# A change to a kernel

A Trainium2 kernel in Tile for eight cores. Each change is traced through the code before it is run; then its result is given, and at the end why.

## The reference

~~~python
import math
import jax, jax.numpy as jnp
from jax import lax
import numpy as np
D_MODEL = 1024
BATCH = 1
SEQ = 512
DEPTH = 2
HEAD_DIM = 64
N_SLOTS = 8
DILATED_GROUPS = ((128, 1), (512, 4), (2048, 16))
N_GROUPS = len(DILATED_GROUPS)
HALF_SPAN = 64
BLK = 64
ATT_WIDTH = N_SLOTS * HEAD_DIM
QKV_WIDTH = N_GROUPS * 3 * ATT_WIDTH
ALIBI_MAX = 8.0
POOL_WINDOWS = (2, 4, 8, 16)
POOL_GROUP = 128
POOL_WIDTH = len(POOL_WINDOWS) * POOL_GROUP
IN_WIDTH = QKV_WIDTH + POOL_WIDTH + 2 * D_MODEL
D_FF = -(-8 * D_MODEL // (3 * 256)) * 256
ALPHA = (2 * DEPTH) ** 0.25
BETA = (8 * DEPTH) ** -0.25
LN_EPS = 1e-5
N_MOD = 6
kernel_name = "hybrid_dilated_attn_pool_deepnorm_adaln"
def layer_norm(x, g=None, b=None):
    xf = x.astype(jnp.float32)
    mu = jnp.mean(xf, axis=-1, keepdims=True)
    var = jnp.mean(jnp.square(xf - mu), axis=-1, keepdims=True)
    y = (xf - mu) * lax.rsqrt(var + LN_EPS)
    if g is not None:
        y = y * g.astype(jnp.float32) + b.astype(jnp.float32)
    return y.astype(x.dtype)
def alibi_slopes():
    n = N_GROUPS * N_SLOTS
    i = jnp.arange(1, n + 1, dtype=jnp.float32)
    return jnp.exp2(-ALIBI_MAX * i / n).reshape(N_GROUPS, N_SLOTS)
def dilated_band_attention(q, k, v, rate, slopes):
    B, S, H, Dh = q.shape
    L = S // rate
    nb = -(-L // BLK)
    Lp = nb * BLK
    def phases(t):
        t = t.reshape(B, L, rate, H, Dh).transpose(0, 2, 3, 1, 4).reshape(B * rate, H, L, Dh)
        return jnp.pad(t, ((0, 0), (0, 0), (0, Lp - L), (0, 0)))
    def windows(t):
        t = jnp.pad(t, ((0, 0), (0, 0), (BLK, BLK), (0, 0))).reshape(B * rate, H, nb + 2, BLK, Dh)
        return jnp.concatenate([t[:, :, :-2], t[:, :, 1:-1], t[:, :, 2:]], axis=3)
    qb = phases(q).reshape(B * rate, H, nb, BLK, Dh)
    kw = windows(phases(k))
    vw = windows(phases(v))
    scores = jnp.einsum('bhnqd,bhnkd->bhnqk', qb, kw).astype(jnp.float32) * (Dh ** -0.5)
    a = jnp.arange(BLK)[:, None]
    cidx = jnp.arange(3 * BLK)[None, :]
    rel = cidx - BLK - a
    kpos = (jnp.arange(nb)[:, None] - 1) * BLK + jnp.arange(3 * BLK)[None, :]
    valid = (jnp.abs(rel) <= HALF_SPAN)[None] & ((kpos >= 0) & (kpos < L))[:, None, :]
    dist = (rate * jnp.abs(rel)).astype(jnp.float32)
    scores = scores - slopes.astype(jnp.float32)[:, None, None, None] * dist[None, None]
    scores = jnp.where(valid, scores, -1e30)
    lse = jax.nn.logsumexp(scores, axis=-1)
    p = jnp.exp(scores - lse[..., None])
    out = jnp.einsum('bhnqk,bhnkd->bhnqd', p.astype(vw.dtype), vw)
    out = out.reshape(B * rate, H, Lp, Dh)[:, :, :L]
    out = out.reshape(B, rate, H, L, Dh).transpose(0, 3, 1, 2, 4).reshape(B, S, H, Dh)
    lse = lse.reshape(B * rate, H, Lp)[:, :, :L]
    lse = lse.reshape(B, rate, H, L).transpose(0, 3, 1, 2).reshape(B, S, H)
    return out, lse
def centred_pool_minus_identity(u, window):
    B, S, C = u.shape
    cs = jnp.concatenate([jnp.zeros((B, 1, C), jnp.float32),
                          jnp.cumsum(u.astype(jnp.float32), axis=1)], axis=1)
    t = jnp.arange(S)
    lo = jnp.clip(t - window // 2, 0, S)
    hi = jnp.clip(t + window // 2, 0, S)
    mean = (cs[:, hi] - cs[:, lo]) / (hi - lo).astype(jnp.float32)[None, :, None]
    return (mean - u.astype(jnp.float32)).astype(u.dtype)
def setup_float32(seed: int = 0) -> dict:
    key = jax.random.key(0)
    ks = jax.random.split(key, 20)
    f32 = jnp.float32
    nrm = lambda k, shape, s: jax.random.normal(k, shape, f32) * s
    L = DEPTH
    return {
        "x": nrm(ks[0], (BATCH, SEQ, D_MODEL), 1.0),
        "c": nrm(ks[1], (BATCH, D_MODEL), 1.0),
        "w_ada": nrm(ks[2], (L, D_MODEL, N_MOD * D_MODEL), 0.2 * D_MODEL ** -0.5),
        "b_ada": nrm(ks[3], (L, N_MOD * D_MODEL), 0.01),
        "w_in": nrm(ks[4], (L, D_MODEL, IN_WIDTH), D_MODEL ** -0.5),
        "w_pool_mix": nrm(ks[5], (L, len(POOL_WINDOWS), POOL_GROUP, POOL_GROUP), POOL_GROUP ** -0.5),
        "pool_scale": 1.0 + nrm(ks[6], (L, POOL_WIDTH), 0.1),
        "w_att_out": nrm(ks[7], (L, ATT_WIDTH, D_MODEL), ATT_WIDTH ** -0.5),
        "w_pool_out": nrm(ks[8], (L, POOL_WIDTH, D_MODEL), POOL_WIDTH ** -0.5),
        "w_o": nrm(ks[9], (L, D_MODEL, D_MODEL), BETA * D_MODEL ** -0.5),
        "ln1_g": 1.0 + nrm(ks[10], (L, D_MODEL), 0.05),
        "ln1_b": nrm(ks[11], (L, D_MODEL), 0.02),
        "w_ffn_in": nrm(ks[12], (L, D_MODEL, 2 * D_FF), D_MODEL ** -0.5),
        "w_ffn_out": nrm(ks[13], (L, D_FF, D_MODEL), BETA * D_FF ** -0.5),
        "ln2_g": 1.0 + nrm(ks[14], (L, D_MODEL), 0.05),
        "ln2_b": nrm(ks[15], (L, D_MODEL), 0.02),
    }
def reference_float32(x, c, w_ada, b_ada, w_in, w_pool_mix, pool_scale, w_att_out, w_pool_out, w_o,
              ln1_g, ln1_b, w_ffn_in, w_ffn_out, ln2_g, ln2_b):
    B, S, D = x.shape
    slopes = alibi_slopes()
    for l in range(DEPTH):
        mod = jax.nn.silu(c) @ w_ada[l] + b_ada[l]
        shift1, scale1, gate1, shift2, scale2, gate2 = [m[:, None, :] for m in jnp.split(mod, N_MOD, axis=-1)]
        h = layer_norm(x) * (1.0 + scale1) + shift1
        proj = h @ w_in[l]
        qkv = proj[..., :QKV_WIDTH].reshape(B, S, N_GROUPS, 3, N_SLOTS, HEAD_DIM)
        pool_in = proj[..., QKV_WIDTH:QKV_WIDTH + POOL_WIDTH]
        gate_att = proj[..., QKV_WIDTH + POOL_WIDTH:QKV_WIDTH + POOL_WIDTH + D]
        gate_pool = proj[..., QKV_WIDTH + POOL_WIDTH + D:]
        outs, lses = [], []
        for g, (_, rate) in enumerate(DILATED_GROUPS):
            o, s = dilated_band_attention(qkv[:, :, g, 0], qkv[:, :, g, 1], qkv[:, :, g, 2], rate, slopes[g])
            outs.append(o)
            lses.append(s)
        wts = jax.nn.softmax(jnp.stack(lses, axis=0), axis=0)
        att = jnp.sum(wts[..., None].astype(x.dtype) * jnp.stack(outs, axis=0), axis=0)
        y_att = att.reshape(B, S, ATT_WIDTH) @ w_att_out[l]
        pu = pool_in.reshape(B, S, len(POOL_WINDOWS), POOL_GROUP)
        pooled = jnp.stack([centred_pool_minus_identity(pu[:, :, i], w) for i, w in enumerate(POOL_WINDOWS)], axis=2)
        pooled = jnp.einsum('bsgc,gcd->bsgd', pooled, w_pool_mix[l]).reshape(B, S, POOL_WIDTH) * pool_scale[l]
        y_pool = pooled @ w_pool_out[l]
        merged = jax.nn.sigmoid(gate_att) * y_att + jax.nn.sigmoid(gate_pool) * y_pool
        mix_out = merged @ w_o[l]
        x = layer_norm(ALPHA * x + (1.0 + gate1) * mix_out, ln1_g[l], ln1_b[l])
        h2 = layer_norm(x) * (1.0 + scale2) + shift2
        a_, b_ = jnp.split(h2 @ w_ffn_in[l], 2, axis=-1)
        ffn_out = (jax.nn.silu(a_) * b_) @ w_ffn_out[l]
        x = layer_norm(ALPHA * x + (1.0 + gate2) * ffn_out, ln2_g[l], ln2_b[l])
    return x
_drawn_inputs = setup_float32
def setup_float32(seed=0):
    import zlib
    import numpy as np
    out = dict(_drawn_inputs(seed))
    spreads = {}
    factors = {'b_ada': 6.908}
    for name, (base, spread) in spreads.items():
        noise = np.random.default_rng([zlib.crc32(name.encode()), seed]).standard_normal(out[name].shape)
        drawn = base * np.exp(spread * noise) if base else spread * noise
        out[name] = __import__('jax').numpy.asarray(drawn.astype(out[name].dtype))
    for name, factor in factors.items():
        out[name] = (out[name] * factor).astype(out[name].dtype)
    return out
def setup_inputs():
    return {k: jnp.asarray(v).astype(jnp.bfloat16) for k, v in setup_float32(0).items()}
def reference(**inputs):
    out = reference_float32(**{k: v.astype(jnp.float32) for k, v in inputs.items()})
    return jax.tree.map(lambda v: v.astype(jnp.bfloat16), out)
~~~

## The kernel

This version passes the check below. Parts that the changes do not touch are left out, as marked.

~~~python
import contextlib
import itertools
import numpy as np
import ml_dtypes
import concourse.bass as bass
import concourse.tile as tile
from concourse import mybir
BF = mybir.dt.bfloat16
F32 = mybir.dt.float32
ALU = mybir.AluOpType
AF = mybir.ActivationFunctionType
AX = mybir.AxisListType
# ... lines 13 to 15 left out
D = 1024
# ... lines 17 to 31 left out
def _tables():
# ... lines 33 to 36 left out
    for ph in range(4):
# ... lines 38 to 45 left out
        for i, (a, pk) in enumerate(nat):
# ... lines 47 to 61 left out
    for wi, w in enumerate(WINDOWS):
# ... lines 63 to 69 left out
        for v, c in enumerate((0, 1, 3)):
# ... lines 71 to 75 left out
def kernel(tc, ins, outs):
# ... lines 77 to 85 left out
    V, A, G, T = nc.vector, nc.scalar, nc.gpsimd, nc.tensor
    with contextlib.ExitStack() as stack:
# ... lines 88 to 111 left out
        for i, nm in enumerate(("ln1_g", "ln1_b", "ln2_g", "ln2_b")):
            G.dma_start(out=rows[i * 16 : i * 16 + 16, 1, :], in_=ins[nm].rearrange("l (k p) -> (l k) p", p=128))
        G.dma_start(out=rows[64:72, 1, :], in_=ins["pool_scale"].rearrange("l (g p) -> (l g) p", p=128))
# ... lines 115 to 118 left out
        QK = ((0, 0, 0), (64, 1, 0), (128, 0, 1), (192, 1, 1), (256, 2, 0), (320, 2, 1))
        def load_qk(l, which):
            v, qkv = w_in_view(l)
            if len(w_in) == l:
                w_in.append(wts.tile([128, 8, 896], BF, name=f"w_in{l}", tag="w_in"))
            t = w_in[l]
            for lo, g, j in which:
                nc.sync.dma_start(out=t[:, :, lo : lo + 64], in_=qkv[:, :, g, j, bass.ds(pid * 64, 64)])
# ... lines 127 to 144 left out
        def load_mix(l):
            t = wts.tile([128, 4, 128], BF, name=f"mix{l}", tag="mix")
            nc.sync.dma_start(out=t[:], in_=ins["w_pool_mix"][l].rearrange("g c d -> c g d"))
            mix.append(t)
        def load_mid(l, i):
            if i == 1:
                t = wts.tile([128, D], BF, name=f"w_o{l}", tag="w_o")
                nc.sync.dma_start(out=t[:], in_=ins["w_o"][l])
                w_o.append(t)
# ... lines 154 to 156 left out
            wpo.append(t)
            t = wts.tile([128, 8, 128], BF, name=f"wap{l}", tag="wap")
            nc.sync.dma_start(out=t[0:64, :, :], in_=ins["w_att_out"][l].rearrange("(r p) n -> p r n", p=64)[:, :, bass.ds(pid * 128, 128)])
            wap.append(t)
        def load_fi(l, i):
            if len(w_fi) == l:
                w_fi.append(wts.tile([128, 8, 2, 352], BF, name=f"w_fi{l}", tag="w_fi", bufs=1))
# ... lines 164 to 167 left out
        def load_fo(l):
# ... lines 169 to 172 left out
            w_fo.append(t)
# ... lines 174 to 178 left out
        load_qk(0, QK[0:2])
# ... lines 180 to 190 left out
        for h in range(2):
# ... lines 192 to 194 left out
            mvs.append(t)
        wcol = cst.tile([128, 8, 128], BF, name="wcol")
        G.memset(wcol[:], 0.0)
# ... lines 198 to 203 left out
        for t in dms:
            G.memset(t[:], 0.0)
# ... lines 206 to 208 left out
        V.scalar_tensor_tensor(out=sc[:], in0=th[:], scalar=1.0, in1=ccol[:], op0=ALU.add, op1=ALU.mult)
        scb = cst.tile([128, 1], BF, name="scb")
        V.tensor_scalar(out=scb[:], in0=sc[:], scalar1=0.5, scalar2=None, op0=ALU.mult)
# ... lines 212 to 214 left out
        def mod_partial(l, lo, n):
            p = ps(f"pm{l}{lo}")
            for j in range(8 * n):
                T.matmul(p[:, j : j + 1], ada[l][:, (8 * lo + j) * 128 : (8 * lo + j + 1) * 128], scb[:], start=True, stop=True)
# ... lines 219 to 221 left out
        def mod_finish(l, lo, n, every):
            tot = cst.tile([128, 8 * n], F32, name=f"pmt{l}{lo}")
            V.tensor_reduce(out=tot[:], in_=every[:].rearrange("p r f -> p f r"), axis=AX.X, op=ALU.add)
            for m in range(lo, lo + n):
                one = 1.0 if m in (1, 2, 4, 5) else 0.0
                V.scalar_tensor_tensor(
                    out=mod[:, l, m, :], in0=tot[:, (m - lo) * 8 : (m - lo) * 8 + 8], scalar=one, in1=bada[:, l, m, :], op0=ALU.add, op1=ALU.add
                )
        kw = dict(skip_group_check=True)
        def warm(n):
            p = ps(f"warm{next(uid)}")
            for _ in range(n):
                T.matmul(p[:], eye[:], ones[:].unsqueeze(1).to_broadcast([128, 4, 128]), start=True, stop=True)
        class Exchange:
            def __init__(self, **dsts):
                self.dsts, self.names, self.inc = dsts, list(dsts), {}
                self.cm = tc.collective(replica_groups=GROUPS, shared_outs=[t[:] for t in dsts.values()], sems=len(dsts))
# ... lines 239 to 241 left out
            def send(self, name, src, **pattern):
                self.inc[name] = self.cc.remote_dma_broadcast_einops(self.dsts[name][:], src, remote_sem=self.sem(name), **pattern)
            def wait(self, name):
                self.cc.wait_inc(self.sem(name), self.inc.pop(name), acquire=[self.dsts[name][:]])
            def go(self, name, src, **pattern):
                self.send(name, src, **pattern)
# ... lines 248 to 251 left out
        def expand(name, col, tag, eng=G):
            t = cst.tile([128, 8, 32], BF, name=name, tag=tag, bufs=2)
            eng.tensor_copy(t[:], col.unsqueeze(2).to_broadcast([128, 8, 32]))
            return t
        class Prep:
            def __init__(self, name, i, g, b, s1=None, s0=None, eng=G):
                self.i, self.s0, self.b = i, s0, b
                self.i, self.double, self.name = i, s1 is not None, name
                if self.double:
                    gs = cst.tile([128, 8], F32, name=f"gs{i}")
                    eng.tensor_tensor(out=gs[:], in0=g, in1=s1, op=ALU.mult)
                    self.ge = expand(f"ge{name}", gs[:], "ge", eng)
                    G.tensor_copy(wcol[:, :, 0], gs[:])
                    G.tensor_tensor(out=wcol[:, :, 32], in0=bk[:, i, :], in1=s1, op=ALU.mult)
                    G.tensor_copy(wcol[:, :, 64], s1)
                    self.stat, self.c4 = stat[i], c4[:, i : i + 1]
                else:
                    self.ge = expand(f"ge{name}", g, "ge", eng)
# ... lines 270 to 274 left out
            def rows(self):
                p = ps(f"rw_{self.name}", (128, 8, 128), BF)
                for k in range(8):
                    T.transpose(p[:, k, :], wcol[:, k, :], eye[:])
                t = self.rowst = cst.tile([128, 8, 128], BF, name=f"rows_{self.name}", tag="rowst", bufs=2)
                A.activation(out=t[:], in_=p[:], func=AF.Copy)
        class Boundary:
            def __init__(self, name, h, prep):
                self.name, self.h, self.p = name, h, prep
            def sums_pe(self, xres, rcv):
                yps = self.yps = ps(f"y_{self.name}", (128, 8, 32))
                T.matmul(yps[:], eye[:], xres[:], start=True, stop=False, **kw)
                for i in range(2):
                    for r in range(8):
                        T.matmul(
                            yps[:, 4 * i : 4 * i + 4, :], eye[:], rcv[i][:, r, :].rearrange("p (m t) -> p m t", m=4),
                            start=False, stop=r == 7, **kw,
                        )
            def sums_act(self):
# ... lines 294 to 310 stand in the diff
                V.tensor_tensor(out=w[:], in0=w[:], in1=self.p.ge[:], op=ALU.mult)
                V.tensor_tensor(out=w[:], in0=w[:], in1=self.bc(self.rb), op=ALU.mult)
                o = rot.tile([128, 8, 32], BF, name="hown")
                V.tensor_tensor(out=o[:], in0=w[:], in1=self.p.sh[:], op=ALU.add)
                return o
            def sums_dve(self):
                self.yg = rot.tile([128, 8, 32], BF, name="yg")
                V.tensor_tensor(out=self.yg[:], in0=self.y[:, 0], in1=self.p.ge[:], op=ALU.mult)
            def sums(self, xres, rcv):
                self.sums_pe(xres, rcv)
                self.sums_act()
                self.sums_dve()
            def stats(self):
                y, sw = self.y, self.p.double and self.p.stat
                if self.p.double:
                    self.sb = ps(f"sb_{self.name}", (128, 3, 32))
                    for i in range(3):
                        for k in range(8):
                            T.matmul(self.sb[:, i, :], sw[:, i, k, :], y[:, 0, k, :], start=i + k == 0, stop=k == 7, **kw)
                st = self.st = ps(f"st_{self.name}", (128, 3, 32))
                for k in range(8):
                    T.matmul(st[:, 0:2, :], mean_w[:], y[:, :, k, :], start=k == 0, stop=k == 7, **kw)
                if self.p.double:
                    for k in range(8):
                        T.matmul(st[:, 2, :], sw[:, 3, k, :], y[:, 1, k, :], start=False, stop=k == 7, **kw)
            def small(self, n, dt=F32):
                return rot.tile([128, 32], dt, name=n)
            def chain_a(self, mid=None):
# ... lines 339 to 342 left out
                if not self.p.double:
                    A.activation(out=msq[:], in_=st[:, 0, :], func=AF.Square)
                    V.scalar_tensor_tensor(out=v1[:], in0=st[:, 1, :], scalar=EPS, in1=msq[:], op0=ALU.add, op1=ALU.subtract)
# ... lines 346 to 355 left out
                V.scalar_tensor_tensor(out=v1[:], in0=st[:, 1, :], scalar=EPS, in1=msq[:], op0=ALU.add, op1=ALU.subtract)
# ... lines 357 to 360 left out
                V.scalar_tensor_tensor(out=e1[:], in0=v1[:], scalar=self.p.c4, in1=st[:, 2, :], op0=ALU.mult, op1=ALU.add)
                V.tensor_tensor(out=mp[:], in0=sb[:, 2, :], in1=mb[:], op=ALU.mult)
                V.tensor_scalar(out=mv[0:1, :], in0=st[0:1, 0, :], scalar1=-1.0, scalar2=None, op0=ALU.mult)
                V.tensor_tensor(out=mp[:], in0=mp[:], in1=c2[:], op=ALU.add)
# ... lines 365 to 368 left out
                V.tensor_tensor(out=self.u[:], in0=self.u[:], in1=e1[:], op=ALU.add)
# ... lines 370 to 384 left out
            def rows(self):
                q = self.q = ps(f"q_{self.name}", (128, 8, 32))
                for k in range(8):
                    T.matmul(q[:, k, :], self.p.rowst[:, k, :], mvs[self.h][:], start=True, stop=True)
            def output(self):
                q = self.q
                w = rot.tile([128, 8, 32], BF, name="w")
                V.tensor_tensor(out=w[:], in0=self.yg[:], in1=q[:], op=ALU.add)
                V.tensor_tensor(out=w[:], in0=w[:], in1=self.bc(self.r2), op=ALU.mult)
                h = rot.tile([128, 8, 32], BF, name="hown")
                V.tensor_tensor(out=h[:], in0=w[:], in1=self.p.sh[:], op=ALU.add)
                return h
            def residual(self):
# ... lines 398 to 403 left out
                x = rot.tile([128, 8, 32], BF, name=f"xres{self.h}")
                V.tensor_tensor(out=x[:], in0=cen[:], in1=self.p.ab[:], op=ALU.add)
                return x
        GATHER = dict(repeat="R p f -> S p R f")
        SCATTER = dict(rearrange="R p (S f) -> S p R f")
        def flat(t):
            return t[:].rearrange("p k t -> p (k t)")
        def h_tiles(name):
            return [act.tile([128, 8, 256], BF, name=f"hT{h}_{name}", tag=f"hT{h}", bufs=2) for h in range(2)]
        tx = ps("tx", (128, 8, 64), BF)
        for k in range(8):
            T.transpose(tx[:, k, :], xin[:, k * 128 : (k + 1) * 128], eye[0:64, 0:64])
        txv = tx[:].rearrange("p k (j f) -> p k f j", f=4)
        ey = act.tile([128, 8, 2, 64], BF, name="ey", tag="gts")
        A.preload_act_table_set(SET_LN)
        hs = [slice(32 * h, 32 * h + 32) for h in range(2)]
        eyv = [ey[:, :, 0, t].rearrange("p k (f j) -> p k f j", f=2) for t in hs]
        V.tensor_copy(eyv[0], txv[:, :, 0:2, :])
        V.tensor_tensor(out=ey[:, :, 1, hs[0]], in0=ey[:, :, 0, hs[0]], in1=ey[:, :, 0, hs[0]], op=ALU.mult)
# ... lines 423 to 429 stand in the diff
        est = [ps(f"est{h}", (128, 2, 32)) for h in range(2)]
        def moments(h):
            for k in range(8):
                T.matmul(est[h][:], mean_w[:], ey[:, k, :, hs[h]], start=k == 0, stop=k == 7)
        pm = ps("pm00")
        for m in range(2):
            if m:
                moments(0)
            for j in range(8 * m, 8 * m + 8):
                T.matmul(pm[:, j : j + 1], ada[0][:, j * 128 : (j + 1) * 128], scb[:], start=True, stop=True)
        moments(1)
        tA, tB = ps("tA", (128, 128), BF), ps("tB", (128, 128), BF)
        T.transpose(tA[:], rows[:, 0, :], eye[:])
        T.transpose(tB[:], rows[:, 1, :], eye[:])
        warm(10)
# ... lines 445 to 447 left out
        def deviation(h):
# ... lines 449 to 451 left out
            V.scalar_tensor_tensor(out=ev[:], in0=est[h][:, 1, :], scalar=EPS, in1=emsq[:], op0=ALU.add, op1=ALU.subtract)
            A.activation(out=er[:], in_=ev[:], func=AF.Ln)
            A.activation(out=erb[:], in_=er[:], func=AF.Exp, scale=-0.5)
            ers.append(erb)
        def centre(h):
            ez = rot.tile([128, 8, 32], BF, name="w")
            V.tensor_tensor(out=ez[:], in0=ey[:, :, 0, hs[h]], in1=b832(est[h][:, 0, :]), op=ALU.subtract)
            ezs.append(ez)
        deviation(0)
        V.tensor_copy(pmm[:], pm[:, 0:16])
        ex.go("m", pmm[:], **GATHER)
        centre(0)
        deviation(1)
        A.preload_act_table_set(SET_EXP)
        V.tensor_tensor(out=ezs[0][:], in0=ezs[0][:], in1=b832(ers[0][:]), op=ALU.mult)
        V.tensor_copy(colA[:], tA[:])
        mod_finish(0, 0, 2, every0)
        xres = []
        for h in range(2):
            ez = ezs[h]
            V.tensor_tensor(out=ez[:], in0=ez[:], in1=mod[:, 0, 1, :].unsqueeze(2).to_broadcast([128, 8, 32]), op=ALU.mult)
            hh = rot.tile([128, 8, 32], BF, name="hown")
            V.tensor_tensor(out=hh[:], in0=ez[:], in1=mod[:, 0, 0, :].unsqueeze(2).to_broadcast([128, 8, 32]), op=ALU.add)
            ex.send(f"h{h}", flat(hh), **GATHER)
            if h == 0:
# ... lines 477 to 483 stand in the diff
        nc.sync.dma_start(out=ttd[:], in_=tt_d[:, :])
        load_v(0, 1)
        poolm = cst.tile([128, 400], BF, name="poolm")
        nc.sync.dma_start(out=poolm[:], in_=pool_d[bass.ds(pid // 2, 1)].rearrange("o p g -> (o p) g"))
        load_mix(0)
        load_gates(0)
        load_mid(0, 0)
        load_ada(0, (2,))
        load_mid(0, 1)
        for h in range(2):
            x = rot.tile([128, 8, 32], BF, name=f"xres{h}")
            V.tensor_scalar(out=x[:], in0=ey[:, :, 0, 32 * h : 32 * h + 32], scalar1=ALPHA, scalar2=None, op0=ALU.mult)
            xres.append(x)
        biasS = cst.tile([128, 1280], BF, name="biasS")
        biasT = cst.tile([128, 512], BF, name="biasT")
        def make_bias(i):
            for dst, src, n0 in (((biasS, tsd, 1024), (biasT, ttd, 256))[i],):
                for g, (a, b) in ((1, (n0, n0 + 128)), (2, (n0 + 128, n0 + 256)), (0, (0, n0))):
                    V.tensor_scalar(out=dst[:, a:b], in0=src[:, a:b], scalar1=slp[:, g : g + 1], scalar2=None, op0=ALU.mult)
# ... lines 503 to 516 left out
        V.tensor_tensor(out=prod[:, :, 2:5:2, :], in0=gb3, in1=gb3, op=ALU.mult)
        V.tensor_tensor(out=prod[:, :, 3, :], in0=gb3[:, :, 0, :], in1=gb3[:, :, 1, :], op=ALU.mult)
        psum5 = cst.tile([128, 15], F32, name="psum5")
        V.tensor_reduce(out=psum5[:], in_=prod[:].rearrange("p i j k -> p (i j) k"), axis=AX.X, op=ALU.add)
# ... lines 521 to 525 left out
        def ln_consts():
            pk = ps("pk", (128, 15))
            T.matmul(pk[:], mean_f[:], psum5[:], start=True, stop=True)
# ... lines 529 to 531 left out
            V.scalar_tensor_tensor(out=c4[:], in0=kk[:, :, 4], scalar=EPS, in1=t1[:], op0=ALU.add, op1=ALU.subtract)
# ... lines 533 to 546 left out
        def make_stat(i):
            s = cst.tile([128, 4, 8, 128], BF, name=f"stat{i}", tag="stat", bufs=2)
            for j, c in enumerate(cols[:, i, j, :] for j in range(4)):
                G.tensor_copy(s[:, j, :, :], c.unsqueeze(2).to_broadcast([128, 8, 128]))
            stat.append(s)
        class Layer:
# ... lines 553 to 560 left out
            def inproj(self, h, b):
                self.evac(h, b, self.mm(h, b))
            def mm(self, h, b):
# ... lines 564 to 566 left out
                for k in range(8):
                    T.matmul(p[:], w[:, k, 128 * b : 128 * b + 128], hv[:, :, k, :], start=k == 0, stop=k == 7)
# ... lines 569 to 587 left out
            def maxima_b(self, half):
# ... lines 589 to 593 left out
                for i in range(2):
                    n0, m0 = 16 + 128 * (2 * half + i), 128 * (2 * half + i)
                    T.matmul(pB[:, 256 * i : 256 * i + 128], q01[64:128, n0 : n0 + 128], k01[64:128, n0 : n0 + 128], start=True, stop=True)
                    T.matmul(pB[:, 256 * i + 128 : 256 * i + 256], q2[64:128, m0 : m0 + 128], k2[64:128, m0 : m0 + 128], start=True, stop=True)
            def maxima_b_dve(self, half):
                pB = self.pB
                for i in range(2):
                    ph = 2 * half + i
                    junk = rot.tile([128, 256], BF, name="junk")
                    V.tensor_tensor_reduce(
                        out=junk[:], in0=pB[:, 256 * i : 256 * i + 256], in1=biasS[:, 1024:1280], scale=1.0,
                        scalar=-3e38, op0=ALU.add, op1=ALU.max, accum_out=self.mx[:, ph : ph + 1],
                    )
            def maxima_a(self, half):
                q01, k01 = qk01
                pA = self.pA = ps(f"sA{self.l}{half}")
                for i in range(2):
                    n0 = 16 + 128 * (2 * half + i)
                    for s in range(4):
                        T.matmul(
# ... lines 614 to 618 left out
            def maxima_a_dve(self, half):
                mx, pA = self.mx, self.pA
                for i in range(2):
                    ph = 2 * half + i
                    junk = rot.tile([128, 256], BF, name="junk")
                    V.tensor_tensor_reduce(
                        out=junk[:], in0=pA[:, 256 * i : 256 * i + 256], in1=biasS[:, 256 * ph : 256 * ph + 256], scale=1.0,
                        scalar=mx[:, ph : ph + 1], op0=ALU.add, op1=ALU.max, accum_out=mx[:, ph : ph + 1],
# ... lines 627 to 632 left out
            def scores(self, half):
# ... lines 634 to 638 left out
                for i, ph in enumerate(phs):
                    T.matmul(
                        pA[:, 256 * i : 256 * i + 256], eye[:], biasT[:, 64 * ph : 64 * ph + 64].unsqueeze(1).to_broadcast([128, 4, 64]),
                        start=i == 0, stop=False, **kw,
                    )
                T.matmul(
                    pB[:].rearrange("p (i n) -> p i n", i=2), eye[:], biasT[:, 256:512].unsqueeze(1).to_broadcast([128, 2, 256]),
                    start=True, stop=False, **kw,
                )
                for i, ph in enumerate(phs):
                    for c in range(4):
                        T.matmul(
                            pA[:, 256 * i + 64 * c : 256 * i + 64 * c + 64], ones[:], dms[ph][:, 32 * c : 32 * c + 64], start=False, stop=False, **kw
                        )
                    T.matmul(
                        pB[:, 256 * i : 256 * i + 256], ones[:], dms[ph][:, 16:144].unsqueeze(1).to_broadcast([128, 2, 128]),
                        start=False, stop=False, **kw,
                    )
                for i, ph in enumerate(phs):
# ... lines 658 to 662 left out
                    for c in range(4):
                        lo, hi = 32 * c, 32 * c + (48 if c == 3 else 64)
                        T.matmul(
                            pA[:, 256 * i + 32 * c + lo : 256 * i + 32 * c + hi], self.kc[:, 2 * c : 2 * c + 2].rearrange("p r f j -> p (r f j)"),
                            q01[0:64, m0 + lo : m0 + hi], start=False, stop=True, **kw,
                        )
                        if c % 2 == 0:
                            o, kx, qx = b[c // 2]
                            T.matmul(o, kx, qx, start=False, stop=True, **kw)
                self.sc = pA, pB
            def scores_act(self, half):
                pt = self.po[half] = []
                for n, p in zip("AB", self.sc):
                    t = rot.tile([128, 512], BF, name=f"pt{n}")
                    A.activation(out=t[:], in_=p[:], func=AF.Exp, scale=0.125)
                    pt.append(t)
            def transposes(self):
                tv = ps(f"tv{self.l}", (128, 4, 128), BF)
                for c in range(4):
                    T.transpose(tv[:, c, :], self.vT0[:, 2 * c : 2 * c + 2].rearrange("p a b j -> p (a b j)"), eye[:])
# ... lines 683 to 685 left out
            def transposes12(self, half):
                tv = ps(f"tw{self.l}{half}", (128, 2, 128), BF)
                for c in range(2):
                    T.transpose(tv[:, c, :], self.vT1[:, 2 * half + c].rearrange("p b j -> p (b j)"), eye[:])
                V.tensor_copy(vo12[half][:], tv[:])
            def pooling(self):
                pp = ps(f"pp{self.l}")
                u = self.u
                for c in range(4):
                    v = (0, 1, 1, 2)[c]
                    T.matmul(pp[64:128, 128 * c : 128 * c + 128], u[:, c, :], poolm[:, 128 * v : 128 * v + 128], start=True, stop=True, **kw)
                    oc = pp[64:128, 128 * c : 128 * c + 128].rearrange("p (r f j) -> p r f j", r=2, f=4)
                    if c > 0:
                        T.matmul(oc[:, 0, :, 0:2], u[:, c - 1, :], poolm[:, 384:392], start=False, stop=True, **kw)
                    if c < 3:
                        T.matmul(oc[:, 1, :, 14:16], u[:, c + 1, :], poolm[:, 392:400], start=False, stop=True, **kw)
                A.activation(
                    out=self.ap[64:128].rearrange("p h r e j -> p h r (e j)"), in_=pp[64:128, :].rearrange("p (r h t) -> p h r t", r=8, h=2),
                    func=AF.Copy,
                )
            def values(self, half):
                l = self.l
                ptA, ptB = self.po[half]
                po, pz = ps(f"o{l}{half}", (128, 128)), ps(f"z{l}{half}", (128, 128))
                first = set()
                def mm(i, dst, lhs, cols, src):
                    key = (id(dst), i)
                    T.matmul(dst[64 * i : 64 * i + 64, cols], lhs, src, start=key not in first, stop=False, **kw)
                    first.add(key)
                for dst in (pz, po):
                    for g in (1, 2):
                        for i in range(2):
                            ph = 2 * half + i
                            lhs = vo12[half][:, i, 64 * g - 64 : 64 * g] if dst is po else ones[:, 0:64]
                            mm(i, dst, lhs, slice(0, 128), ptB[:, 256 * i + 128 * (g - 1) : 256 * i + 128 * g])
                    for c in range(4):
                        a, b = (16 if c == 0 else 0), (48 if c == 3 else 64)
                        for i in range(2):
                            lhs = vo0[:, c, :] if dst is po else ones[:, 0:64]
                            mm(i, dst, lhs, slice(32 * c - 16 + a, 32 * c - 16 + b), ptA[:, 256 * i + 64 * c + a : 256 * i + 64 * c + b])
                rz = rot.tile([128, 128], F32, name="rz")
                V.reciprocal(rz[:], pz[:])
                for i in range(2):
                    s = slice(64 * i, 64 * i + 64)
                    V.tensor_tensor(
                        out=self.ap[0:64, half, :, i, :], in0=po[s, :].rearrange("p (r j) -> p r j", r=8),
                        in1=rz[s, :].rearrange("p (r j) -> p r j", r=8), op=ALU.mult,
                    )
            def pool_weights(self):
                l = self.l
                pmx = ps(f"pmx{l}", (128, 4, 128), BF)
                for g in range(4):
                    T.transpose(pmx[:, g, :], mix[l][:, g, :], eye[:])
# ... lines 739 to 743 left out
            def pool_weights2(self):
                l = self.l
                for i in range(2):
                    p = ps(f"pw{l}{i}")
                    for r in range(4 * i, 4 * i + 4):
                        T.matmul(
# ... lines 750 to 753 left out
            def project(self, h, apR):
                l = self.l
                ya, yp = ps(f"ya{l}{h}", (128, 256)), ps(f"yp{l}{h}", (128, 256))
                for r in range(8):
                    T.matmul(ya[:], wap[l][0:64, r, :], apR[0:64, r, :], start=r == 0, stop=r == 7)
                    T.matmul(yp[:], wap[l][64:128, r, :], apR[64:128, r, :], start=r == 0, stop=r == 7)
                return ya, yp
            def merge(self, h, y2):
                uv = []
                for a, y in enumerate(y2):
                    t = rot.tile([128, 256], BF, name=f"uv{a}")
                    V.scalar_tensor_tensor(
                        out=t[:], in0=self.gts[:, a, 256 * h : 256 * h + 256], scalar=1.0, in1=y[:], op0=ALU.add, op1=ALU.mult
                    )
                    uv.append(t)
                merged = rot.tile([128, 256], BF, name="merged")
                V.tensor_tensor(out=merged[:], in0=uv[0][:], in1=uv[1][:], op=ALU.add)
                return merged
        BANKS = ((0, 1), (2, 3), (4, 5), (6,), (7,))
        def partial_mm(name, terms, lo=0, hi=5):
# ... lines 774 to 782 stand in the diff
            for i, p in res:
                for j, m in enumerate(BANKS[i]):
                    dst = part[m // 4][:, :, m % 4, :]
                    src = p[:, 256 * j : 256 * j + 256].rearrange("p (s t) -> p s t", s=8)
                    if eng[i] == "a":
                        A.activation(out=dst, in_=src, func=AF.Identity, scale=gc[:, m : m + 1])
                    else:
                        V.tensor_scalar(out=dst, in0=src, scalar1=gc[:, m : m + 1], scalar2=None, op0=ALU.mult)
        def partial(name, terms, part, gc, eng, lo=0, hi=5):
            for i in range(lo, hi):
                partial_evac(partial_mm(name, terms, i, i + 1), part, gc, eng)
        def partial_send(key, name, terms, part, gc, eng):
            for i, (lo, hi) in enumerate(((0, 2), (2, 5))):
                partial(name, terms, part, gc, eng, lo, hi)
                ex.send(f"{key}{i}", part[i][:].rearrange("p s m t -> p (s m t)"), **SCATTER)
        def part_tiles(name):
            return [[act.tile([128, 8, 4, 32], BF, name=f"{name}{h}{i}", tag=f"part{h}{i}") for i in range(2)] for h in range(2)]
        def rcv_tiles(key, name, h, **kw):
            return {f"{key}{i}": act.tile([128, 8, 128], BF, name=f"{name}{h}{i}", tag=f"rcv{h}{i}", **kw) for i in range(2)}
        def wait2(key):
            for i in range(2):
                ex.wait(f"{key}{i}")
            return [ex.dsts[f"{key}{i}"] for i in range(2)]
        def ffn_mm(l, h, i, a):
# ... lines 807 to 809 left out
            for k in range(8):
                T.matmul(p[0:n, :], w_fi[l][:, k, a, 128 * i : 128 * i + n], hv[:, :, k, :], start=k == 0, stop=k == 7)
            return p[0:n, :], n
        def ffn_a(pn):
# ... lines 814 to 817 left out
            V.scalar_tensor_tensor(out=uu[0:n, :], in0=t[0:n, :], scalar=1.0, in1=p, op0=ALU.add, op1=ALU.mult)
            return uu
        def ffn_b(l, h, i, uu, pn, hid):
            p, n = pn
            hd = act.tile([128, 256], BF, name=f"hid{l}{h}{i}", tag=f"hid{h}{i}")
            V.tensor_tensor(out=hd[0:n, :], in0=uu[0:n, :], in1=p, op=ALU.mult)
            hid.append(hd)
        def ffn_tile(l, h, i, hid):
            uu = ffn_a(ffn_mm(l, h, i, 0))
            ffn_b(l, h, i, uu, ffn_mm(l, h, i, 1), hid)
        def ffn_terms(l, hid):
            def term(i):
                n = 96 if i == 2 else 128
                return (lambda m: w_fo[l][0:n, i, 128 * m : 128 * m + 128]), hid[i][0:n, :]
            return [term(i) for i in range(3)]
# ... lines 833 to 839 left out
        for l in range(L):
            lay = Layer(l)
            def open_a():
                tiles = {f"ap{h}": act.tile([128, 8, 256], BF, name=f"apR{l}{h}", tag=f"apR{h}") for h in range(2)}
                for h in range(2):
                    tiles.update(rcv_tiles(f"r{h}", f"ra{l}", h, bufs=2 - h))
                tiles.update(rcv_tiles("s0", f"rf{l}", 0, bufs=2))
                for h, t in enumerate(h_tiles(f"f{l}")):
                    tiles[f"h{h}"] = t
                if l == 0:
                    tiles["m"] = cst.tile([128, 8, 8], F32, name="every0b")
                    tiles["m3"] = cst.tile([128, 8, 24], F32, name="every0c")
                    tiles["m1"] = cst.tile([128, 8, 24], F32, name="every1")
                return Exchange(**tiles)
            if l == 0:
                lay.inproj(0, 0)
                ln_consts()
                make_stat(0)
# ... lines 858 to 872 stand in the diff
            else:
                lay.inproj(0, 0)
                p01 = lay.mm(0, 1)
                pend.sums_pe(xres_old[1], rf1)
                lay.evac(0, 1, p01)
                pend.sums_act()
                pend.sums_dve()
                p02 = lay.mm(0, 2)
                pend.stats()
                p03 = lay.mm(0, 3)
                pend.chain()
                pend.rows()
                hh = pend.output()
                ex.send("h1", flat(hh), **GATHER)
                p04 = lay.mm(0, 4)
                lay.evac(0, 2, p02)
# ... lines 889 to 892 left out
                ex.send("m2", pmm[:], **GATHER)
                lay.inproj(0, 5)
                dma_gate(hh[0:1, 0, 0:16])
                load_fi(1, 1)
                xres.append(pend.residual())
# ... lines 898 to 902 left out
                ex.wait("m2")
                ex.close()
                lay.inproj(1, 1)
                lay.pool_weights2()
                mod_finish(1, 3, 3, ex.dsts["m2"])
                gcs = [gate_col(l, 2), gate_col(l, 5)]
                ex = open_a()
                stat.append(None)
                prep = Prep(f"1{l}", 2 * l, *bnds[2 * l], mod[:, l, 4, :], mod[:, l, 3, :])
                stat.pop()
                make_stat(2)
                prep.stat = stat[2]
                prep.late()
                lay.maxima_a(0)
                lay.maxima_a_dve(0)
                lay.inproj(1, 3)
# ... lines 919 to 933 stand in the diff
                load_ada(0, (3, 4, 5))
                load_fi(0, 0)
                load_fi(0, 1)
                pmm = mod_partial(0, 2, 1)
                ex.send("m", pmm[:], **GATHER)
                lay.inproj(1, 2)
                lay.pool_weights()
                lay.inproj(0, 5)
                lay.maxima_b(1)
                lay.maxima_a(1)
                lay.maxima_b_dve(1)
                lay.maxima_a_dve(1)
                lay.pool_weights2()
                lay.inproj(0, 6)
            else:
                load_fo(1)
                lay.inproj(1, 0)
                lay.inproj(1, 2)
                lay.inproj(0, 6)
# ... lines 953 to 958 left out
            parts = part_tiles(f"pa{l}")
            if l == 0:
                ex.wait("m")
                mod_finish(0, 2, 1, ex.dsts["m"])
                gcs = [gate_col(l, 2)]
            y2 = lay.project(0, ex.dsts["ap0"])
            lay.inproj(1, 5 - (l == 0))
            mg = [lay.merge(0, y2)]
            if l == 0:
                pmm = mod_partial(0, 3, 3)
                ex.send("m3", pmm[:], **GATHER)
            lay.transposes12(1)
            partial_send("r0", f"wo{l}0", [(wo_term, mg[0][:])], parts[0], gcs[0], "avavv")
            lay.scores(1)
            lay.scores_act(1)
            lay.inproj(1, 5 + (l == 1))
            if l == 0:
                ex.wait("m3")
                mod_finish(0, 3, 3, ex.dsts["m3"])
                gcs.append(gate_col(l, 5))
                prep = Prep(f"1{l}", 2 * l, *bnds[2 * l], mod[:, l, 4, :], mod[:, l, 3, :], eng=V)
            A.preload_act_table_set(SET_LN)
            lay.values(1)
            ex.send("ap1", lay.ap[:, 1].rearrange("p r e j -> p (r e j)"), **GATHER)
            if l == 0:
                prep.rows()
            b0, b1 = bds = [Boundary(f"1{l}{h}", h, prep) for h in range(2)]
            rcv = wait2("r0")
            b0.sums_pe(xres[0], rcv)
# ... lines 988 to 1001 left out
            ex.send("h0", flat(hh), **GATHER)
            if l == 0:
                lay.evac(1, 6, p16)
                dma_gate(hh[0:1, 0, 0:16])
                ada.append(wts.tile([128, 6 * D], BF, name="ada1", tag="ada", bufs=1))
# ... lines 1007 to 1009 left out
            mg.append(lay.merge(1, y2))
            warm(3)
            partial_send("r1", f"wo{l}1", [(wo_term, mg[1][:])], parts[1], gcs[0], "avavv")
            if l == 0:
                dma_gate(parts[1][1][0:1, 0, 2, 0:16])
                load_fo(0)
                load_qk(1, QK)
            hT = [ex.dsts["h0"], ex.dsts["h1"]]
            hid = [[], []]
# ... lines 1019 to 1021 left out
            b1.sums_pe(xres[1], wait2("r1"))
            b1.sums_act()
            ffn_b(l, 0, 0, uu[0], ffn_mm(l, 0, 0, 1), hid[0])
# ... lines 1025 to 1027 left out
            b1.chain_a(lambda: ffn_b(l, 0, 1, uu[1], fb1, hid[0]))
            b1.chain_b()
            ffn_b(l, 0, 2, uu[2], fb2, hid[0])
# ... lines 1031 to 1033 left out
            ex.send("h1", flat(hh), **GATHER)
            parts = part_tiles(f"pf{l}")
            partial_send("s0", f"fo{l}0", ffn_terms(l, hid[0]), parts[0], gcs[1], "avava")
            if l == 0:
                pmm = mod_partial(1, 0, 3)
                ex.send("m1", pmm[:], **GATHER)
                dma_gate(parts[0][1][0:1, 0, 3, 0:16])
# ... lines 1041 to 1044 left out
            else:
                prep = Prep("21", 3, lnv[:, 2, 1, :], lnv[:, 3, 1, :], eng=V)
            xres = [bds[0].residual()]
            if l == 1:
                xres.append(bds[1].residual())
            ex.wait("h1")
            uu = [ffn_a(ffn_mm(l, 1, i, 0)) for i in range(2)]
            if l == 0:
                ex.wait("m1")
                mod_finish(1, 0, 3, ex.dsts["m1"])
                prep = Prep("20", 1, *bnds[1], mod[:, 1, 1, :], mod[:, 1, 0, :], eng=V)
            rf0 = wait2("s0")
            ex.close()
            prep.late()
            old, bds = bds, [Boundary(f"2{l}{h}", h, prep) for h in range(2)]
            uu.append(ffn_a(ffn_mm(l, 1, 2, 0)))
            A.preload_act_table_set(SET_LN)
            tiles = rcv_tiles("r1", f"rf{l}", 1, bufs=1)
# ... lines 1063 to 1070 left out
                    for i in range(2):
                        pool, tag = ((wts, "w_in"), (cst, "stat"))[i]
                        fall[f"o{h}{i}"] = tiles[f"o{h}{i}"] = pool.tile([32, 8, 512], BF, name=f"fall{h}{i}", tag=tag, bufs=2)
            ex = Exchange(**tiles)
            if l == 0:
                bds[0].sums_pe(xres[0], rf0)
                bds[0].sums_act()
                ffn_b(l, 1, 0, uu[0], ffn_mm(l, 1, 0, 1), hid[1])
                prep.rows()
                bds[0].sums_dve()
                bds[0].stats()
                fb1, fb2 = ffn_mm(l, 1, 1, 1), ffn_mm(l, 1, 2, 1)
                bds[0].chain_a(lambda: ffn_b(l, 1, 1, uu[1], fb1, hid[1]))
                bds[0].chain_b()
                ffn_b(l, 1, 2, uu[2], fb2, hid[1])
                bds[0].rows()
# ... lines 1087 to 1099 stand in the diff
            if l == 0:
                ex.wait("h0")
                rf1 = wait2("r1")
                dma_gate(rf1[1][0:1, 0, 0:16])
                load_mix(1)
                load_mid(1, 0)
                load_mid(1, 1)
                load_fi(1, 0)
                hT = hN
                xres = [bds[0].residual()]
                pend = bds[1]
        ov = out[0].rearrange("(r j f) d -> j f r d", r=8, f=4)
        def transposed(h, o):
            tos = []
            for i in range(2):
                to = ps(f"to{h}{i}", (32, 512), BF)
                for k in range(4):
                    T.transpose(to[:, 128 * k : 128 * k + 128], o[:, 4 * i + k, :], eye[:])
                tos.append(to)
            return tos
        def finish(h, i, to):
# ... lines 1121 to 1125 left out
            ex.send(f"o{h}{i}", fin[:], **GATHER)
        def store(h, i):
            ex.wait(f"o{h}{i}")
            for e, eng in enumerate((nc.sync, nc.sync if h == 0 else nc.scalar)):
                eng.dma_start(out=ov[:, 2 * h + e, :, 512 * i : 512 * i + 512], in_=fall[f"o{h}{i}"][16 * e : 16 * e + 16])
        f1 = bds[1]
# ... lines 1132 to 1135 left out
        f1.sums_pe(xres_old[1], wait2("r1"))
# ... lines 1137 to 1149 left out
~~~

## The check

Each version is built for the chip and then run in the instruction-level simulator with its race detector on. The run must end, and the outputs must be finite and agree with the reference within bounds. A version can fail by a data race, a semaphore race, a deadlock, NaN or inf, wrong values, a read of memory that it has not written, or a refusal by the build. The simulator fills memory that was never written with NaN and refuses most reads of bytes that still belong to an earlier tile. Tile gives a tile its slot at its first write; tiles of one tag take their slots in the order in which the code first writes them, while other ready work may be reordered; a deadlock over slots is found when the kernel is built.

## Change 1, to the kernel above

~~~diff
--- before.py
+++ after.py
@@ -294,17 +294,22 @@
                 self.y = rot.tile([128, 2, 8, 32], BF, name="ysq")
                 A.activation(out=self.y[:, 0], in_=self.yps[:], func=AF.Copy)
                 A.activation(out=self.y[:, 1], in_=self.yps[:], func=AF.Square)
-            def sums_pool(self, xres, rcv):
+            def sums_split(self, xres, rcv):
                 y = self.y = rot.tile([128, 2, 8, 32], BF, name="ysq")
-                acc = act.tile([128, 8, 32], F32, name="acc")
-                for i in range(2):
+                steps = []
+                for i, eng in enumerate((G, V)):
+                    acc = act.tile([128, 4, 32], F32, name=f"acc{i}")
                     m = slice(4 * i, 4 * i + 4)
                     v = rcv[i][:].rearrange("p r (m t) -> p r m t", m=4)
-                    for r in range(8):
-                        G.tensor_tensor(
-                            out=acc[:, m, :] if r < 7 else y[:, 0, m, :], in0=v[:, r], in1=acc[:, m, :] if r else xres[:, m, :], op=ALU.add
-                        )
-                G.tensor_tensor(out=y[:, 1], in0=y[:, 0], in1=y[:, 0], op=ALU.mult)
+                    def add(r, eng=eng, acc=acc, m=m, v=v):
+                        eng.tensor_tensor(out=acc[:] if r < 7 else y[:, 0, m, :], in0=v[:, r], in1=acc[:] if r else xres[:, m, :], op=ALU.add)
+                    if i == 0:
+                        for r in range(8):
+                            add(r)
+                    else:
+                        steps = [lambda r=r, add=add: add(r) for r in range(8)]
+                steps.append(lambda: V.tensor_tensor(out=y[:, 1], in0=y[:, 0], in1=y[:, 0], op=ALU.mult))
+                return steps
             def direct(self):
                 w = rot.tile([128, 8, 32], BF, name="w")
                 V.tensor_tensor(out=w[:], in0=self.y[:, 0], in1=self.bc(self.mb), op=ALU.subtract)
@@ -423,7 +428,7 @@
         A.activation(out=eyv[1], in_=txv[:, :, 2:4, :], func=AF.Copy)
         V.tensor_tensor(out=ey[:, :, 1, hs[1]], in0=ey[:, :, 0, hs[1]], in1=ey[:, :, 0, hs[1]], op=ALU.mult)
         dma_gate(ey[0:1, 0, 1, 0:16])
-        load_qk(0, QK[2:4])
+        load_qk(0, QK[2:5])
         every0 = cst.tile([128, 8, 16], F32, name="every0")
         hT = h_tiles("l0")
         ex = Exchange(m=every0, h0=hT[0], h1=hT[1])
@@ -477,7 +482,7 @@
                 centre(1)
                 V.tensor_tensor(out=ezs[1][:], in0=ezs[1][:], in1=b832(ers[1][:]), op=ALU.mult)
         dma_gate(hh[0:1, 0, 0:16])
-        load_qk(0, QK[4:6])
+        load_qk(0, QK[5:6])
         load_v(0, 0)
         nc.sync.dma_start(out=slp[:], in_=slopes_d[bass.ds(pid, 1)].rearrange("o p g -> (o p) g"))
         nc.sync.dma_start(out=tsd[:], in_=ts_d[:, :])
@@ -774,9 +779,12 @@
             res = []
             for i in range(lo, hi):
                 p = ps(f"{name}{i}")
-                for j, m in enumerate(BANKS[i]):
-                    for n, (lhs, rhs) in enumerate(terms):
-                        T.matmul(p[:, 256 * j : 256 * j + 256], lhs(m), rhs, start=n == 0, stop=n == len(terms) - 1)
+                order = [(n, j, m) for j, m in enumerate(BANKS[i]) for n in range(len(terms))]
+                if i == 0:
+                    order.sort(key=lambda e: e[0] == 2)
+                for n, j, m in order:
+                    lhs, rhs = terms[n]
+                    T.matmul(p[:, 256 * j : 256 * j + 256], lhs(m), rhs, start=n == 0, stop=n == len(terms) - 1, **kw)
                 res.append((i, p))
             return res
         def partial_evac(res, part, gc, eng):
@@ -858,15 +866,15 @@
                 make_stat(1)
                 lay.inproj(0, 1)
                 lay.inproj(1, 1)
+                lay.inproj(1, 0)
+                lay.inproj(0, 2)
                 make_bias(0)
-                lay.inproj(0, 2)
-                lay.inproj(1, 0)
+                make_bias(1)
                 lay.inproj(0, 3)
                 lay.maxima_b(0)
                 lay.maxima_a(0)
                 lay.maxima_b_dve(0)
                 lay.maxima_a_dve(0)
-                make_bias(1)
                 ex = open_a()
                 lay.inproj(1, 3)
                 lay.inproj(0, 4)
@@ -919,15 +927,13 @@
                 prep.rows()
             lay.scores(0)
             lay.scores_act(0)
+            if l == 0:
+                lay.transposes12(0)
             lay.transposes()
-            if l == 0:
-                lay.transposes12(0)
-                lay.pooling()
-                lay.values(0)
-            else:
+            if l == 1:
                 lay.inproj(1, 4)
-                lay.values(0)
-                lay.pooling()
+            lay.values(0)
+            lay.pooling()
             ex.send("ap0", lay.ap[:, 0].rearrange("p r e j -> p (r e j)"), **GATHER)
             dma_gate(lay.ap[0:1, 0, 0, 0, :])
             if l == 0:
@@ -1087,13 +1093,23 @@
                 hh = bds[0].output()
                 ex.send("h0", flat(hh), **GATHER)
             else:
-                bds[0].sums_pool(xres[0], rf0)
+                steps = bds[0].sums_split(xres[0], rf0)
                 for i in range(3):
                     ffn_b(l, 1, i, uu[i], ffn_mm(l, 1, i, 1), hid[1])
+                    for f in steps[3 * i : 3 * i + 3]:
+                        f()
+            name, terms, p1 = f"fo{l}1", ffn_terms(l, hid[1]), parts[1]
+            partial(name, terms, p1, gcs[1], "avava", 0, 2)
+            ex.send("r10", p1[0][:].rearrange("p s m t -> p (s m t)"), **SCATTER)
+            if l == 1:
                 bds[0].stats()
+            res = partial_mm(name, terms, 2, 5)
+            if l == 1:
                 bds[0].chain()
+            partial_evac(res, p1, gcs[1], "avava")
+            ex.send("r11", p1[1][:].rearrange("p s m t -> p (s m t)"), **SCATTER)
+            if l == 1:
                 oo = bds[0].direct()
-            partial_send("r1", f"fo{l}1", ffn_terms(l, hid[1]), parts[1], gcs[1], "avava")
             if l == 0:
                 xres.append(old[1].residual())
             xres_old = xres
~~~

### Trace

1. Hunks in order.
 a. `sums_pool` becomes `sums_split`: tiles `acc0`, `acc1` of `[128, 4, 32]` F32, tile `ysq`, engines G and V.
 b. `load_qk(0, QK[2:5])` and later `QK[5:6]`: columns of `w_in[0]` at 256 move to the earlier load.
 c. `partial_mm`: matmul order inside PSUM tile 0 of each call group, and `**kw` on every matmul.
 d. Layer 0 start: `inproj(1, 0)`, `inproj(0, 2)` and `make_bias(1)` move earlier.
 e. `transposes12`, `transposes`, `values`, `pooling` are reordered for layer 0.
 f. The tail of the layer: `sums_split` steps are interleaved with `ffn_b`, and `partial_send("r1", ...)` is unrolled with `stats` and `chain` between its pieces and `direct` after them.

2. `sums_split`, G half (i=0): m = 0:4. At r=0 it writes `acc[:]` from `v[:, 0]` and `xres[:, 0:4, :]`. At r=3 it writes `acc` from `v[:, 3]` and `acc`. At r=7 it writes `y[:, 0, 0:4, :]`. Eight additions of bf16 into F32 are the old arithmetic. All operands are in SBUF, legal for G.

3. V half (i=1): does a late-bound closure pick the wrong half or r? `def add(r, eng=eng, acc=acc, m=m, v=v)` and `lambda r=r, add=add` bind at definition. `steps` gets 8 adds plus the square, so 9 entries. The loop takes `steps[0:3]`, `[3:6]`, `[6:9]`: the square is the ninth and comes after the r=7 write of the V half. G's write of `y[:, 0, 0:4]` was traced earlier, so the tracked read-after-write edge covers both halves. No element of `ysq` is left out: two halves of `y[:, 0]`, then all of `y[:, 1]`.

4. Space and slots of `acc0`, `acc1`: 4·32·4 = 512 bytes each, against 1024 for the old `acc`. If both shared one slot, `acc1` would wait for G's eight adds, which depend only on `rcv[0]` and `xres`; no cycle arises.

5. `load_qk`: QK[4] is `(256, 2, 0)` and QK[5] is `(320, 2, 1)`. Together with QK[0:2] and QK[2:5] the six 64-column pieces are each loaded once. `len(w_in) == l` is false after the first call, so no second tile appears. Only timing moves.

6. `partial_mm`, bank tile 0. `BANKS[0]` is `(0, 1)`, so j=0 owns columns 0:256 and j=1 owns 256:512 of `p`. `ps` with its default shape has an unseen body, but the slices need 512 F32 columns, 2048 bytes, which is one bank. For the output projection `terms` has one entry, n is only 0, the sort key is False throughout and nothing moves; each matmul is start and stop.

7. The FFN projection has three terms (`for i in range(3)`). The list is (0,0,0),(1,0,0),(2,0,0),(0,1,1),(1,1,1),(2,1,1) as (n,j,m). `order.sort(key=lambda e: e[0] == 2)` is stable, giving (0,0),(1,0),(0,1),(1,1),(2,0),(2,1) as (n,j). Is the accumulation of j=0 still intact when its last term comes?

8. By the written bits:
 - (n0,j0) `start=True`: clears the bank's bits, overwrites columns 0:256, sets their bits.
 - (n1,j0) start False: bits set, adds.
 - (n0,j1) `start=True`: the Trainium skill (PSUM page) states that a first matmul clears the bits over the whole 2 KiB bank for the quadrants it writes, whichever bytes it writes. All four quadrants are written, so the bits of columns 0:256 go to clear. Data there stay. Bits of 256:512 are then set.
 - (n1,j1): adds.
 - (n2,j0) start False: bits of 0:256 are clear, so it overwrites. The sum of terms 0 and 1 is lost.
 - (n2,j1): bits set, adds; j=1 comes out right.
 
9. Could something restore the sum? TensorE writes land in program order, and tile `p` is evacuated only afterwards, so the evacuation reads term 2 alone in columns 0:256. In the former order j=0 was complete before j=1 cleared its bits, and clearing leaves data, so it was safe. `**kw` is `skip_group_check=True`, so by its name the group check is switched off for these matmuls; no error is to be expected there. The other tiles: i=1 and 2 hold `(2, 3)` and `(4, 5)` in the old order, i=3 and 4 hold one block each; these are right.

10. Size of the error. D_FF is 11·256 = 2816, 352 rows per core, split 128+128+96. Every core's m=0 block keeps 96 of 352 rows, in both halves (`fo{l}0` and `fo{l}1`) and both layers. So output channels 0..127 lose about 73 % of the FFN contribution. That contribution is roughly 0.3 rms (BETA is 0.5, the gated hidden about 0.6), so about 0.25 is missing against a residual of about 1.4, an eighth of the channels, twice. The values stay finite: nothing unwritten is read, since the data of 0:256 were written.

11. Layer 0 start: `make_bias(1)` reads `ttd` and `slp`. Both DMAs (`out=ttd[:]`, `out=slp[:]`) are traced before, and its target `biasT` is created before too. `biasT` has no reader until `scores`. `inproj(1, 0)` reads received `hT` and loaded columns; the body of `mm` is partly left out, but block 0 needs QK[0:2], which is loaded first.

12. Reordered attention: `values(0)` uses `vo12[0]`, written by `transposes12(0)`, and `vo0`, filled by `transposes` as its name suggests (that line is left out); both precede it. `values` writes `ap[0:64, 0]` and `pooling` writes `ap[64:128]`, disjoint partitions, and both precede the send of `ap0`. Layer 1 keeps its order.

13. The tail: `partial` 0..2 then the `r10` send, `partial_mm` 2..5 holds three PSUM tiles, then the evacuation and the `r11` send. At layer 1 `stats` adds one `st` tile (prep "21" is not double), so four tiles are live around `chain`. The number of PSUM slots is left out; each tile's readers depend on nothing later in the queue that the printed lines show. `r10` and `r11` keep names and patterns, one increment each, consumed by `wait2("r1")`. Evacuation uses `eng[i]` with i from 2 to 4, as before.

14. Forecast. One certain fault stands on every schedule: the sorted order lets the start of block j=1 clear the bits of block j=0, whose third term then overwrites. No hang, NaN or race was found that would come before it. The run should end with finite, wrong channels 0..127.

Verdict before the run: it gives wrong values (chance of passing: 3 in 100).

### Result

The version gave wrong values.

~~~text
AssertionError: relative error 9.487623e-02 > 2e-2
assert 0.09487623478939326 < 0.02
~~~

## Trying a fix

Step 8 of the trace names this fault. The relative error 9.487623e-02 against 2e-2 fits its lost two-term sum in `partial_mm`, set off by `order.sort`. The bank needs one clearing, by its first matmul; restricting `start` keeps the delayed third term.

~~~diff
--- before.py
+++ after.py
@@ -785,5 +785,5 @@
                 for n, j, m in order:
                     lhs, rhs = terms[n]
-                    T.matmul(p[:, 256 * j : 256 * j + 256], lhs(m), rhs, start=n == 0, stop=n == len(terms) - 1, **kw)
+                    T.matmul(p[:, 256 * j : 256 * j + 256], lhs(m), rhs, start=n + j == 0, stop=n == len(terms) - 1, **kw)
                 res.append((i, p))
             return res
~~~

Only n=0, j=0 clears the bank, over all four quadrants. The first matmul of j=1 finds clear bits and overwrites; every later term adds. The new risk is that j=1 relies on j=0 being issued first, but their first matmuls need the same `rhs` and the code order puts j=0 ahead. The failing run reached the comparison, so a hidden deadlock is unlikely; a second wrong value remains barely possible. Chance of passing: 94 in 100.

The patched version passed the check.

The run confirms the cure: with one clearing matmul per tile the outputs agree with the reference; the patched version was not run on a chip. The patch cures the fault, adds no order and gives up nothing of the change, the delayed third term included. Dropping the `order.sort` lines would also mend it, but would lose that delay. The other hunks passed only together with it, so none is proven alone.

## Why change 1 failed

The Trainium skill's PSUM page decides the case: a first matmul clears the written bits of its whole bank on the quadrants it writes, and leaves the data. Before the change the second block's start came only after the first block had finished, so its data stayed intact. The page's rule was measured on trn2, so a chip would give the same wrong sums without an error.

The trace in hindsight. The forecast was right. Two points of steps 8 and 9 decided it and hold: the bank-wide clearing of bits, and nothing that restores the sum afterwards.

The size estimate in step 10 (0.25 against 1.4 on an eighth of the channels) is a rough guess; it gives about 0.06 per occurrence, the same order as the measured error.

Steps 11, 12 and 13 rested partly on left-out lines (`mm`, the fill of `vo0`, the PSUM slot count). The patched version keeps those reorderings and `sums_split` and passes, so in the simulator they cause no failure in this combination; that settles nothing about the chip.

To carry over. When a change reorders matmuls of two accumulation groups that share a PSUM bank and quadrant, follow the written bits through the new order: a start flag raised while the other group is open discards that group's partial sum.
